# A change to a kernel

A Trainium2 kernel in raw Bass. Each change is traced through the code before it is run; then its result is given, and at the end why.

## The inputs

From the reference program:

~~~python
D_MODEL = 1024
BATCH = 1
SEQ = 2048
DEPTH = 1
CHUNK = 64
Q_BLOCK = 128
HEAD_DIM = 64
D_MIX = D_MODEL
A_HEADS = 8
A_WIDTH = A_HEADS * HEAD_DIM
A_KV_DIM = HEAD_DIM
IDX_HEADS = 4
IDX_DIM = 64
TOPK_MAX = 256
B_HEADS = 8
B_KV_HEADS = 2
B_GROUP = B_HEADS // B_KV_HEADS
B_WIDTH = B_HEADS * HEAD_DIM
WINDOW = 128
WIN_CHUNKS = WINDOW // CHUNK
N_ALIBI = A_HEADS + B_HEADS
ALPHA = (2 * DEPTH) ** 0.25
BETA = (8 * DEPTH) ** -0.25
LN_EPS = 1e-5
SPLITS = (A_WIDTH, A_KV_DIM, A_KV_DIM, A_WIDTH, IDX_HEADS * IDX_DIM, IDX_DIM, IDX_HEADS,
          B_WIDTH, B_KV_HEADS * HEAD_DIM, B_KV_HEADS * HEAD_DIM, B_WIDTH)
IN_COLS = sum(SPLITS)
V_SLICES = (2, 9)
kernel_name = "hybrid_dsa_swa_sink_deepnorm"
_drawn_inputs = setup_inputs
def setup_inputs(seed: int = 0) -> dict:
    key = jax.random.key(seed)
    k_x, k_in, k_out, k_sink, k_g, k_b = jax.random.split(key, 6)
    x = jax.random.normal(k_x, (BATCH, SEQ, D_MODEL), jnp.float32)
    col_scale = np.concatenate([np.full((s,), BETA if i in V_SLICES else 1.0, np.float32)
                                for i, s in enumerate(SPLITS)])
    w_in = (jax.random.normal(k_in, (DEPTH, D_MODEL, IN_COLS), jnp.float32)
            * (D_MODEL ** -0.5) * jnp.asarray(col_scale))
    w_out = jax.random.normal(k_out, (DEPTH, D_MIX, D_MODEL), jnp.float32) * (D_MIX ** -0.5) * BETA
    sinks = jax.random.normal(k_sink, (DEPTH, B_HEADS), jnp.float32) * 0.5
    ln_g = 1.0 + 0.02 * jax.random.normal(k_g, (DEPTH, D_MODEL), jnp.float32)
    ln_b = 0.02 * jax.random.normal(k_b, (DEPTH, D_MODEL), jnp.float32)
    return {"x": x, "w_in": w_in, "w_out": w_out, "sinks": sinks, "ln_g": ln_g, "ln_b": ln_b}
def setup_inputs(seed=0):
    import zlib
    import numpy as np
    out = dict(_drawn_inputs(seed))
    spreads = {}
    factors = {}
    for name, (base, spread) in spreads.items():
        noise = np.random.default_rng([zlib.crc32(name.encode()), seed]).standard_normal(out[name].shape)
        drawn = base * np.exp(spread * noise) if base else spread * noise
        out[name] = __import__('jax').numpy.asarray(drawn.astype(out[name].dtype))
    for name, factor in factors.items():
        out[name] = (out[name] * factor).astype(out[name].dtype)
    return out
~~~

## The kernel

This version passes the check below. Parts that the changes do not touch are left out, as marked.

~~~python
from contextlib import ExitStack
import numpy as np
import concourse.bass as bass
from concourse import mybir
F32 = mybir.dt.float32
F32R = mybir.dt.float32r
BF16 = mybir.dt.bfloat16
I32 = mybir.dt.int32
U16 = mybir.dt.uint16
I16 = mybir.dt.int16
ALU = mybir.AluOpType
ACT = mybir.ActivationFunctionType
AX_X = mybir.AxisListType.X
P = 128
L = 2048
D = 1024
KT = D // P
NB = L // P
NPAIR = NB // 2
HALF = L // 2
H = 8
HD = 64
IH = 4
TOPK = 256
BIG = float(2.0 ** 100)
N_TILES = 20
KEY_TILES = 4
VN = 196
WIN = 192
# ... lines 30 to 38 stand in the diff
X_ITEMS = 2 * KT + 2
def projection_order():
    placed = []
    def put(time, *piece):
        placed.append((time, len(placed), piece))
# ... lines 44 to 84 left out
    end = {place: ended[(*place, 2 * KT - 1)] for place in tiles}
# ... lines 86 to 93 left out
            time = end[tiles[n - 2]] + PROJ["lag_round"]
            put(time, "round_w", *place)
            put(time + 0.5, "split_w", *place)
            put(end[tiles[n - 4]] + 4.0 if n >= 4 else 5.0 + n, "load_w", *place)
# ... lines 98 to 101 left out
    for k in range(KT):
        time = ended[(0, N_TILES - 1, 2 * k + 1)] + 0.05
        put(time + 0.0 if k >= 2 else time - 30.0, "load_x", KT + 2 + k)
        put(time + 0.1, "round_x", KT + 2 + k)
        put(time + 0.2, "split_x", KT + 2 + k)
    for half in range(2):
# ... lines 108 to 113 stand in the diff
INDEX_AT = {0: 6, 7: 7}
MASKS_AT = {b: pair for b, (pair, first, n) in SEARCH_AT.items() if first + n == 32}
WAIT = {"count": 0.072, "turn_a": 1.8, "columns_a": 0.405, "window": 4.6, "scan": 1.875,
        "exp_b": 0.3, "turn_b": 2.34, "mix_b": 0.23, "columns_b": 0.64, "masks": 20,
        "index": 1.54, "dots": 3.3, "sortable": 20.0}
def attention_step(b):
# ... lines 120 to 122 left out
    def search_step():
# ... lines 124 to 161 left out
    total, so_far, placed, order = sum(w for _, w in pieces), 0.0, 0, []
# ... lines 163 to 187 left out
def run_projection(engine_pieces):
    for kind, *what in projection_order():
        if kind in engine_pieces:
            engine_pieces[kind](*what)
def hybrid_kernel(nc, xT, w_tiles, w_norm, w_out, x_res, sinks, ln_g, ln_b, c_ident,
                  c_upper, c_pow, c_extm, c_extk, c_pos, c_bias, c_sel, proj, masks, y_t, out):
    with ExitStack() as ctx:
        def sem(name):
            return ctx.enter_context(nc.semaphore(name))
        def sb(stack, name, shape, dt):
            return stack.enter_context(nc.sbuf_tensor(name, shape, dt))
        psum = ctx.enter_context(nc.psum_tensor("psum", [P, 8, 512], F32))
        vw = sb(ctx, "vw", [P, NB, 200], F32)
        ident = sb(ctx, "ident", [P, P], F32)
# ... lines 202 to 206 left out
        with ExitStack() as topk:
# ... lines 208 to 211 left out
            relu = sb(topk, "relu", [P, IH, 512], F32)
# ... lines 213 to 216 left out
            equal = half_rows[:, :, 0:L]
            rank = score[:, :, :].bitcast(I16)[:, :, L:2 * L]
            with ExitStack() as early:
                x_hi = sb(early, "x_hi", [P, KT, HALF], F32R)
                x_lo = sb(early, "x_lo", [P, KT, HALF], F32R)
# ... lines 222 to 265 stand in the diff
                zb = sb(late, "zb", [P, H], F32)
                ez = sb(late, "ez", [P, H], F32)
                sum_b = sb(late, "sum_b", [P, H], F32)
# ... lines 269 to 274 stand in the diff
            wo_lo = sb(last, "wo_lo", [P, KT, D], F32R)
            yt_raw = sb(last, "yt_raw", [P, 2, KT, P], F32)
            yt_hi = sb(last, "yt_hi", [P, 2, KT, P], F32R)
            yt_lo = sb(last, "yt_lo", [P, 2, KT, P], F32R)
            x_row = sb(last, "x_row", [P, 2, D], F32)
# ... lines 280 to 289 left out
        w_lo_ok = sem("w_lo_ok")
        x_in = [sem(f"x_in{i}") for i in range(4)]
        x_hi_ok = sem("x_hi_ok")
        x_lo_ok = sem("x_lo_ok")
        x_used = sem("x_used")
        tile_mm = sem("tile_mm")
        tile_out = sem("tile_out")
        stored = [sem(f"stored{i}") for i in range(2)]
        norm_mm = sem("norm_mm")
# ... lines 299 to 302 left out
        ki_lo_ok = sem("ki_lo_ok")
# ... lines 304 to 308 left out
        summed = sem("summed")
# ... lines 310 to 316 left out
        sign_accepted = sem("sign_accepted")
        sign_moved = sem("sign_moved")
# ... lines 319 to 325 stand in the diff
        sink_in = sem("sink_in")
# ... lines 327 to 332 stand in the diff
        gate_b_in = sem("gate_b_in")
        mask_in = [sem(f"mask_in{i}") for i in range(2)]
# ... lines 335 to 337 left out
        qa_split = sem("qa_split")
        qb_split = sem("qb_split")
# ... lines 340 to 352 left out
        b_stored = sem("b_stored")
# ... lines 354 to 359 left out
        a_prob = sem("a_prob")
# ... lines 361 to 392 left out
        def x_parts(m):
            if KT <= m < KT + 2:
                ks = slice(4 * (m - KT), 4 * (m - KT) + 4)
# ... lines 396 to 406 left out
        def chunks_before(p):
            return sum(2 * len(chunks(i)) for i in range(1, p))
        def n_dots_to(p, j, c, h):
            return 2 * (chunks_before(p) + j * len(chunks(p)) + c // 512) + h // 2
        def wait_if(engine, s, value):
            if not (isinstance(value, int) and value <= 0):
                engine.wait_ge(s, value)
        def proj_tile(tile, half):
            return proj.rearrange("(t p) n -> t p n", p=P)[bass.ds(tile, 1), :, half * HALF:(half + 1) * HALF] \
# ... lines 416 to 426 stand in the diff
                    sp.wait_ge(w_lo_ok, n - 1)
                sp.dma_start(raw[:, n % 2, :], w_tiles[t]).then_inc(raw_in[n % 2], 16)
            def load_x(m):
                if m >= 4:
                    sp.wait_ge(x_lo_ok, m - 3 if m < KT + 2 else m - 1)
# ... lines 432 to 437 left out
            def load_index(p):
                for i in range(2):
                    sp.wait_ge(stored[i], 16 * (p // 4 * N_TILES // 2 + 1))
                if p > 1:
                    sp.wait_ge(qi_lo_ok, p - 1)
                for r in range(2):
# ... lines 444 to 463 stand in the diff
                for r in range(2):
                    sp.dma_start(qa_raw[HD * r:HD * r + HD, :, :], proj[ROW_QA:ROW_QA + H * HD, P * b:P * b + P]
                                 .rearrange("(h d) t -> d h t", d=HD)).then_inc(qa_in, 16)
# ... lines 467 to 472 stand in the diff
                    sp.dma_start(qb_raw[rows, :, :], proj[ROW_QB:ROW_QB + H * HD, P * b:P * b + P]
# ... lines 474 to 479 stand in the diff
            def store_masks(p):
                sp.wait_ge(mask_ok, p)
                for j in range(2):
                    sp.dma_start(masks[2 * p + j, :, 0:nd(p)], above[:, j, 0:nd(p)]).then_inc(mask_out, 16)
            def load_rows(b):
# ... lines 485 to 488 left out
                             .rearrange("(k p) t -> p k t", p=P)).then_inc(y_in[s], 16)
# ... lines 490 to 497 stand in the diff
            for b in range(NB + 2):
                if 2 <= b < NB:
                    sp.wait_ge(mask_out, 32 * (b // 2))
                    sp.wait_ge(a_used, units_to(b - 2))
                    sp.dma_start(mask[:, b % 2, 0:P * (b + 1)], masks[b, :, 0:P * (b + 1)]) \
# ... lines 503 to 508 left out
                if b in (NB - 1, NB):
                    sp.wait_ge(mask_out, 32 * (NPAIR - 1))
                    for k in range(4 * (b - NB + 1), 4 * (b - NB + 2)):
                        if k >= 2:
                            sp.wait_ge(wo_lo_ok, k - 1)
# ... lines 514 to 519 stand in the diff
                if 0 < b < NB:
                    sp.wait_ge(b_gated, b)
                    load_gate(gate_b, ROW_G + 4 * P, b, gate_b_in)
                if 1 <= b <= NB:
# ... lines 524 to 528 left out
            sp.wait_ge(a_gated, NB)
            sp.wait_ge(a_stored, 16 * NB)
            sp.wait_ge(b_stored, 16 * NB)
            sp.dma_start(gains[:, :], ln_g.broadcast_to([P, D])).then_inc(ln_in, 16)
            sp.dma_start(shifts[:, :], ln_b.broadcast_to([P, D])).then_inc(ln_in, 16)
            for b in range(2, NB):
                load_rows(b)
            for i in range(3):
                sp.wait_ge(out_dma[i], 16 * len(range(i, NB, 3)))
        @block.gpsimd
        def _(pool):
# ... lines 540 to 542 left out
            done = {"w": 0, "x": 0, "keys": 0}
            def split_w(half, t):
# ... lines 545 to 547 left out
                nc.gpsimd.tensor_tensor(w_lo[:, u, :, :].rearrange("p k c -> p (k c)"), raw[:, u, :],
                                        w_hi[:, u, :, :].bitcast(F32).rearrange("p k c -> p (k c)"),
                                        ALU.subtract).then_inc(w_lo_ok, 1)
                done["w"] = n + 1
            def split_x(m):
                if m >= KT + 2:
                    pool.wait_ge(x_hi_ok, m + 1)
                    hi, lo = x_parts(m)
                    nc.gpsimd.tensor_tensor(lo, x_stage(m), hi.bitcast(F32), ALU.subtract).then_inc(x_lo_ok, 1)
                    done["x"] = m + 1
            def split_keys(half):
                pool.wait_ge(ki_hi_ok, half + 1)
                nc.gpsimd.tensor_tensor(ki_lo[:, half * HALF:(half + 1) * HALF], ki_raw[:, :],
                                        ki_hi[:, half * HALF:(half + 1) * HALF].bitcast(F32),
                                        ALU.subtract).then_inc(ki_lo_ok, 1)
                done["keys"] = half + 1
            def split_index(p):
                wait_if(pool, w_lo_ok, done["w"])
                wait_if(pool, x_lo_ok, done["x"])
                wait_if(pool, ki_lo_ok, done["keys"])
                pool.wait_ge(qi_hi_ok, p)
# ... lines 569 to 596 stand in the diff
                nc.gpsimd.tensor_tensor(qb_mix[HD:P, :, :], qb_raw[HD:P, :, :],
                                        qb_mix[HD:P, :, :].bitcast(F32), ALU.subtract).then_inc(qb_split, 1)
            def split_qa(b):
                s = b % 2
# ... lines 601 to 607 stand in the diff
                        .then_inc(pos_ok, 16)
                nc.gpsimd.memset(qa_ext[HD:HD + H, s, :, :].bitcast(F32), 0.0).then_inc(qa_zero, 1)
                pool.wait_ge(qa_round, b + 1)
                nc.gpsimd.tensor_tensor(qa_mix[HD:P, s, :, :], qa_raw[HD:P, :, :],
                                        qa_mix[HD:P, s, :, :].bitcast(F32), ALU.subtract).then_inc(qa_split, 1)
            def store_a(b):
                pool.wait_ge(a_gated, b + 1)
                pool.dma_start(y_t[0:4 * P, P * b:P * b + P].rearrange("(k p) t -> p k t", p=P),
                               yt_a[:, :, :]).then_inc(a_stored, 16)
            def store_b(b):
                pool.wait_ge(b_gated, b + 1)
                pool.dma_start(y_t[4 * P:D, P * b:P * b + P].rearrange("(k p) t -> p k t", p=P),
                               yt_b[:, :, :]).then_inc(b_stored, 16)
            def split_w_out(k):
                if k == 0:
                    pool.wait_ge(qa_split, NB)
# ... lines 624 to 626 left out
            def split_y(b):
                s = b % 2
# ... lines 629 to 635 stand in the diff
                       "split_y": split_y})
            pool.wait_ge(a_gated, NB)
            nc.gpsimd.memset(minus_half[:, :], -0.5).then_inc(setup_pool, 1)
            pool.wait_ge(setup_pool, 5)
            for b in range(NB + 1):
# ... lines 641 to 648 left out
        def _(act):
            done = {"count": 0}
            def copy(dst, src, **kw):
                return nc.scalar.activation(dst, src, ACT.Copy, **kw)
            def round_w(half, t):
# ... lines 654 to 659 left out
            def round_x(m):
# ... lines 661 to 665 left out
            def evacuate(half, t):
# ... lines 667 to 672 left out
            def store(half, t):
# ... lines 674 to 676 left out
            def load_keys(half):
# ... lines 678 to 683 left out
            def leave_norm(b):
# ... lines 685 to 689 left out
            def round_keys(half):
                act.wait_ge(ki_in, 32 * (half + 1))
                copy(ki_hi[:, half * HALF:(half + 1) * HALF], ki_raw[:, :]).then_inc(ki_hi_ok, 1)
            def store_masks(p):
                act.wait_ge(mask_ok, p)
                for j in range(2):
                    act.dma_start(masks[2 * p + j, :, 0:nd(p)], above[:, j, 0:nd(p)]).then_inc(mask_out, 16)
            def search_step(p, i):
# ... lines 698 to 708 left out
                if done["count"] == 1:
                    act.wait_ge(limit_ok, NPAIR - 1)
                act.wait_ge(sign_counted, done["count"])
                nc.scalar.activation(accept[:, 0:1], count[:, 0:1], ACT.Sign, scale=-1.0,
                                     bias=limit[:, p:p + 1]).then_inc(sign_accepted, 1)
                act.wait_ge(sign_accepted, done["count"])
                nc.scalar.activation(u, accept[:, 0:1], ACT.Identity, scale=2.0 ** (30 - i),
                                     bias=u).then_inc(sign_moved, 1)
            def queries(p):
                act.wait_ge(qi_in, 32 * p)
                if p > 1:
                    act.wait_ge(dots, 2 * chunks_before(p))
                copy(qi_split[:, :, :], qi_raw[:, :, :]).then_inc(qi_hi_ok, 1)
            def index_relu(p, j, c, w, h, bank):
                n_dots = n_dots_to(p, j, c, h)
# ... lines 724 to 752 stand in the diff
                if b:
                    act.wait_ge(b_logits, b)
                copy(qb_mix[:, :, :], qb_raw[:, :, :])
                copy(kb_hi[:, :, j0:WIN], kb_raw[:, :, j0:WIN]).then_inc(qb_round, 1)
# ... lines 757 to 768 stand in the diff
                    act.wait_ge(b_max, b + 1)
                    nc.scalar.activation(ez[:, :], zb[:, :], ACT.Exp)
                seen = lb[:, h, HD + j0:HD + WIN]
                last = nc.scalar.activation(seen, seen, ACT.Exp, bias=nmb[:, h:h + 1],
                                            scale=0.125, accum_out=sum_b[:, h:h + 1])
                if h == H - 1:
                    last.then_inc(b_exp, 1)
            def turn_b(b):
# ... lines 777 to 780 left out
                copy(flat(ptb_own[:, :, :]), psum[:, 0:2, :].rearrange("p b n -> p (b n)")).then_inc(b_pt, 1)
            def exp_a(b, kt, g):
# ... lines 783 to 786 left out
                nc.scalar.activation(prob[:, unit % 3, :], psum[:, 4 + unit % 2, :], ACT.Exp,
                                     scale=0.125).then_inc(a_prob, 1)
# ... lines 789 to 802 left out
            run_steps({"queries": queries, "dots": chunk_relu, "exp_b": exp_b,
                       "turn_b": turn_b, "next_b": round_qb, "unit": exp_a, "leave_a": leave_a,
                       "next_a": round_qa, "w_out": round_w_out, "split_y": round_y, "search": search_step})
# ... lines 806 to 814 left out
        def _(pe):
            done = {"dots": 0, "norms": 0}
# ... lines 817 to 845 left out
            def index_dots(p, j, c, w, h0, bank):
                n_dots = n_dots_to(p, j, c, h0)
                if n_dots >= 2:
                    pe.wait_ge(relued, n_dots - 1)
# ... lines 850 to 855 left out
            def early_dots(p, j, c, w, h0):
                if (j, c, h0) == (0, 0, 0):
                    pe.wait_ge(qi_lo_ok, p)
                    pe.wait_ge(ki_lo_ok, 1 + (p >= 4))
                pe.wait_ge(norm_out, done["norms"])
                index_dots(p, j, c, w, h0, 4)
                done["dots"] += 1
            def chunk_dots(p, j, c, w):
                for h0 in (0, 2):
                    index_dots(p, j, c, w, h0, 0)
# ... lines 866 to 874 stand in the diff
                if b - 1 in INDEX_AT:
                    pe.wait_ge(relued, 2 * chunks_before(INDEX_AT[b - 1] + 1))
# ... lines 877 to 880 left out
                for h in range(H):
                    o = psum[:, h // 2, WIN * (h % 2) + j0:WIN * (h % 2) + WIN]
                    pe.matmul(o, qb_mix[:, h, :], kb_hi[:, h // 4, j0:WIN], start=True, stop=False)
                    last = pe.matmul(o, qb_mix[:, h, :], kb_lo[:, h // 4, j0:WIN], start=False, stop=True)
                last.then_inc(b_logits, 1)
# ... lines 886 to 891 stand in the diff
                    pe.wait_ge(b_biased, b + 1)
# ... lines 893 to 897 left out
                for k0 in range(c, min(c + 1024, n_keys), 512):
# ... lines 899 to 901 left out
                    last = pe.matmul(psum[:, bank, 0:w], qa_ext[:, s, h, :], ka_ext[:, s, k0:k0 + w],
                                     start=True, stop=not diag)
                    if diag:
                        last = pe.matmul(psum[:, bank, w - P:w], power[:, h, :], upper[:, 0, :],
                                         start=False, stop=True)
# ... lines 907 to 913 stand in the diff
                                        ident[:, :])
                    if b:
                        last = pe.transpose(psum[:, 2 + h // 4, P * (h % 4):P * (h % 4) + P],
                                            lb[:, h, 0:P], ident[:, :])
                last.then_inc(b_turned, 1)
            def minus_max(b):
                pe.wait_ge(a_neg, b + 1)
                pe.wait_ge(b_pt, b + 1)
                pe.transpose(psum[:, 1, 0:P], neg_max[:, :], ident[:, :]).then_inc(a_negt, 1)
# ... lines 923 to 930 left out
            def unit_logits(b, kt, g):
# ... lines 932 to 936 left out
                ks = slice(P * kt, P * kt + P)
# ... lines 938 to 945 left out
            def unit(b, kt, g):
                u = units_to(b - 1) + 2 * kt + g
                if (kt, g) == (0, 0):
# ... lines 949 to 955 stand in the diff
                    if b:
# ... lines 957 to 962 left out
            def turn_a(b):
                pe.wait_ge(a_outsb, b + 1)
                pe.wait_ge(b_pt, min(b + 2, NB))
                if b + 1 in INDEX_AT:
                    pe.wait_ge(relued, 2 * chunks_before(INDEX_AT[b + 1] + 1))
# ... lines 968 to 1010 left out
        def _(dve):
            v = nc.vector
            done = {"prep": 0, "begun": 0, "count": 0, "sum": 0, "b_step": 0}
            def step(ins):
# ... lines 1015 to 1021 left out
            def index_sum(p, j, c, w, h0):
                n_dots = n_dots_to(p, j, c, h0)
# ... lines 1024 to 1050 left out
            def search_step(p, i):
# ... lines 1052 to 1104 left out
            def split_x(m):
                if m < KT + 2:
                    dve.wait_ge(x_hi_ok, m + 1)
                    hi, lo = x_parts(m)
# ... lines 1109 to 1118 stand in the diff
            step(v.memset(mask[0:HD, 1, P + HD:2 * P], -BIG))
            v.memset(lb[:, :, 0:HD], 0.0)
            v.memset(mb[:, :], 0.0).then_inc(setup_dve, 1)
            def window(b):
# ... lines 1123 to 1125 left out
                    dve.wait_ge(b_turned, b)
                ps = psum[:, 0:4, 0:2 * WIN].rearrange("p b (h j) -> p b h j", h=2)[:, :, :, j0:WIN]
# ... lines 1128 to 1133 stand in the diff
                small(v.tensor_tensor(mb2[:, :], mb[:, :], sink8[:, :], ALU.max))
                small(v.tensor_scalar(nmb[:, :], mb2[:, :], -0.125, None, ALU.mult))
                v.tensor_tensor(zb[:, :], nmb[:, :], sink1[:, :], ALU.add).then_inc(b_max, 1)
            def scan_max(b, h, c):
# ... lines 1138 to 1147 left out
                v.tensor_tensor_reduce(out=junk[:, scan % 2, 0:w], in0=src, in1=mask[:, s, c:c + w],
                                       scale=1.0, scalar=-3.0e38, op0=ALU.add, op1=ALU.max,
# ... lines 1150 to 1154 left out
                if n_keys > 1024:
                    small(v.tensor_tensor(neg_max[:, 0:H], part_max[:, 0, :], part_max[:, 1, :], ALU.max))
                    v.tensor_scalar(neg_max[:, 0:H], neg_max[:, 0:H], -1.0, None, ALU.mult).then_inc(a_neg, 1)
                else:
                    v.tensor_scalar(neg_max[:, 0:H], part_max[:, 0, :], -1.0, None, ALU.mult).then_inc(a_neg, 1)
# ... lines 1160 to 1165 stand in the diff
                v.tensor_tensor(qa_ext[HD:HD + H, s, :, :], psum[0:H, 1, 0:P].unsqueeze(1).broadcast_to([H, H, P]),
                                sel[:, :, :], ALU.mult).then_inc(a_ext, 1)
            def mix_b(b):
# ... lines 1169 to 1171 left out
                v.tensor_tensor(y_b[:, :, :], psum[:, 0, :].rearrange("p (h d) -> p h d", h=H),
                                rec_b[:, :].unsqueeze(2).broadcast_to([P, H, HD]), ALU.mult).then_inc(b_y, 1)
# ... lines 1174 to 1229 left out
def shape_constants():
# ... lines 1231 to 1236 left out
    upper = np.maximum(q[None, :] - q[:, None], 0).astype(np.float32)
    power = np.stack([-2.0 * 8 * 2.0 ** -h * eye for h in range(H)], 1).astype(np.float32)
    upper = upper * slopes[0]
    upper_hi = round12(upper)
    upper = np.stack([upper_hi, upper - upper_hi], 1)
# ... lines 1242 to 1251 left out
    bias = np.where(seen[:, None, :], -sbl[None, :, None] * dist[:, None, :], np.float32(-BIG)).astype(np.float32)
    sel = np.repeat(np.eye(H, dtype=np.float32)[:, :, None], P, 2)
    return dict(c_ident=eye, c_upper=upper, c_pow=power, c_extm=extm,
                c_extk=extk, c_pos=pos, c_bias=bias, c_sel=sel)
def kernel(**inputs):
# ... lines 1257 to 1261 left out
    order = np.r_[1152:1408, 1408:1472, 512:576, 1988:2116, 0:512, 1476:1988, 640:1152, 2244:2756]
# ... lines 1263 to 1265 left out
    arrays = dict(xT=x.T, w_tiles=w_tiles, w_norm=w_norm, w_out=w_out, x_res=x,
                  sinks=np.asarray(inputs["sinks"]), ln_g=np.asarray(inputs["ln_g"]),
                  ln_b=np.asarray(inputs["ln_b"]), **shape_constants())
    arrays = {k: np.ascontiguousarray(a) for k, a in arrays.items()}
    args = {k: nc.dram_tensor(k, a.shape, F32, kind="ExternalInput").ap() for k, a in arrays.items()}
    args["proj"] = nc.dram_tensor("proj", (N_TILES * P, L), F32, kind="Internal").ap()
    args["masks"] = nc.dram_tensor("masks", (NB, P, L), BF16, kind="Internal").ap()
    args["y_t"] = nc.dram_tensor("y_t", (D, L), F32, kind="Internal").ap()
    args["out"] = nc.dram_tensor("out", (1, L, D), F32, kind="ExternalOutput").ap().rearrange("a l d -> (a l) d")
# ... lines 1275 to 1277 left out
~~~

## The check

Each version is built for the chip and then run in the instruction-level simulator with its race detector on. The run must end, and the outputs must be finite and agree with the reference within bounds. A version can fail by a data race, a semaphore race, a deadlock, NaN or inf, wrong values, a read of memory that it has not written, or a refusal by the build. The simulator fills memory that was never written with NaN and refuses most reads of bytes that still belong to an earlier tile.

## Change 1, to the kernel above

~~~diff
--- before.py
+++ after.py
@@ -30,9 +30,7 @@
 ROW_QI, ROW_KI, ROW_KA, ROW_KB, ROW_QA, ROW_QB, ROW_G = 0, 256, 320, 384, 512, 1024, 1536
 ALPHA = 2.0 ** 0.25
 EPS = 1e-5
-PROJ = {"start": 7.0, "index1": 62.0, "index2": 122.0, "index3": 197.0, "index4": 306.0, "index5": 414.0,
-        "pace": 1.25, "step": 0.85, "step_n": 0.27, "order": 4.2, "masks": 3.0, "masks_n": 3.2, "lag_relu": 1.3,
-        "lag_sum": 2.4, "lag_out": 0.3, "lag_round": 0.4, "lag_store": 0.8, "lag_norm": 0.3, "queries": 10.0}
+PROJ = {"keys_a": 440.0, 'start': 6.547, 'index1': 60.738, 'index2': 123.678, 'index3': 197.394, 'index4': 308.652, 'index5': 414.0, 'pace': 1.298, 'step': 0.852, 'step_n': 0.31, 'order': 4.718, 'masks': 4.29, 'masks_n': 3.28, 'lag_relu': 1.254, 'lag_sum': 2.4, 'lag_out': 0.496, 'lag_round': 0.677, 'lag_store': 0.8, 'lag_norm': 0.3, 'queries': 11.126}
 NORMS_AFTER = {(0, 2): (2, 3), (0, 4): (4, 5), (0, 6): (6, 7), (0, 8): (0, 1),
                (1, 2): (8, 9), (1, 4): (10, 11), (1, 6): (12, 13), (1, 8): (14, 15)}
 NORM_ORDER = [b for place in sorted(NORMS_AFTER) for b in NORMS_AFTER[place]]
@@ -108,6 +106,18 @@
         put(end[(half, 2)] + 3.5, "load_keys", half)
         put(end[(half, 2)] + 8.0, "round_keys", half)
         put(end[(half, 2)] + 8.5, "split_keys", half)
+    spare = end[(1, 8)] + 12.0
+    for i in range(2):
+        put(spare + i, "keys_rest", i)
+    ready = PROJ["keys_a"]
+    put(ready, "load_keys_a")
+    for i in range(2):
+        put(ready + 6.0 + 8.0 * i, "round_keys_a", i)
+        put(ready + 6.5 + 8.0 * i, "split_keys_a", i)
+    put(end[(1, N_TILES - 3)] + 5.0, "power")
+    put(end[(1, N_TILES - 3)] + 5.0, "load_qb", 0)
+    put(end[(1, N_TILES - 2)] + 1.5, "round_qb", 0)
+    put(end[(1, N_TILES - 2)] + 2.0, "split_qb", 0)
     return [piece for _, _, piece in sorted(placed)]
 SEARCH_AT = {1: (6, 0, 5), 2: (6, 5, 5), 3: (6, 10, 5), 4: (6, 15, 5), 5: (6, 20, 6), 6: (6, 26, 6),
              8: (7, 0, 6), 9: (7, 6, 6), 10: (7, 12, 5), 11: (7, 17, 5), 12: (7, 22, 5), 13: (7, 27, 5)}
@@ -222,44 +232,36 @@
                 raw = sb(early, "raw", [P, 2, KT * P], F32)
                 w_hi = sb(early, "w_hi", [P, 2, KT, P], F32R)
                 w_lo = sb(early, "w_lo", [P, 2, KT, P], F32R)
+                staged = sb(early, "staged", [P, 2, HALF], F32)
                 wn_hi = sb(early, "wn_hi", [P, KT, VN], F32R)
                 wn_lo = sb(early, "wn_lo", [P, KT, VN], F32R)
-                staged = sb(early, "staged", [P, 2, HALF], F32)
                 ki_raw = sb(early, "ki_raw", [P, HALF], F32)
                 x_raw = sb(early, "x_raw", [P, 2, HALF], F32)
             with ExitStack() as late:
-                qb_raw = sb(late, "qb_raw", [P, H, P], F32)
-                kb_raw = sb(late, "kb_raw", [P, 2, WIN], F32)
-                qb_mix = sb(late, "qb_mix", [P, H, P], F32R)
-                kb_hi = sb(late, "kb_hi", [P, 2, WIN], F32R)
-                kb_lo = sb(late, "kb_lo", [P, 2, WIN], F32R)
                 bias = sb(late, "bias", [P, H, WIN], F32)
                 lb = sb(late, "lb", [P, H, 2 * P], F32)
                 ptb_own = sb(late, "ptb_own", [P, H, P], F32)
                 ptb_prev = sb(late, "ptb_prev", [P, H, P], F32)
-                ka_ext = sb(late, "ka_ext", [P, 2, L], F32R)
-                ka_mix = sb(late, "ka_mix", [P, L], F32R)
+                y_b = sb(late, "y_b", [P, H, HD], F32)
+                gate_b = sb(late, "gate_b", [P, 4, P], F32)
                 qa_raw = sb(late, "qa_raw", [P, H, P], F32)
-                gate_a = sb(late, "gate_a", [P, 4, P], F32)
-                gate_b = sb(late, "gate_b", [P, 4, P], F32)
+                yt_b = sb(late, "yt_b", [P, 4, P], F32)
                 mask = sb(late, "mask", [P, 2, L], BF16)
                 qa_ext = sb(late, "qa_ext", [P, 2, H, P], F32R)
                 qa_mix = sb(late, "qa_mix", [P, 2, H, P], F32R)
+                prob = sb(late, "prob", [P, 3, 512], F32)
+                y_a = sb(late, "y_a", [P, H, HD], F32)
+                qb_raw = sb(late, "qb_raw", [P, H, P], F32)
+                power = sb(late, "power", [P, H, P], F32R)
+                qb_mix = sb(late, "qb_mix", [P, H, P], F32R)
+                out_a = sb(late, "out_a", [65, 2, 512], F32)
+                kb_raw = sb(late, "kb_raw", [P, 2, WIN], F32)
+                kb_hi = sb(late, "kb_hi", [P, 2, WIN], F32R)
                 upper = sb(late, "upper", [P, 2, P], F32R)
-                power = sb(late, "power", [P, H, P], F32R)
+                sel = sb(late, "sel", [H, H, P], BF16)
                 ident4 = sb(late, "ident4", [P, 4, P], BF16)
-                sel = sb(late, "sel", [H, H, P], BF16)
-                prob = sb(late, "prob", [P, 3, 512], F32)
-                out_a = sb(late, "out_a", [65, 2, 512], F32)
-                y_a = sb(late, "y_a", [P, H, HD], F32)
-                y_b = sb(late, "y_b", [P, H, HD], F32)
-                yt_a = sb(late, "yt_a", [P, 4, P], F32)
-                yt_b = sb(late, "yt_b", [P, 4, P], F32)
-                junk = sb(late, "junk", [P, 2, 1024], BF16)
+                neg_max = sb(late, "neg_max", [P, P], F32)
                 part_max = sb(late, "part_max", [P, 2, H], F32)
-                neg_max = sb(late, "neg_max", [P, P], F32)
-                sink8 = sb(late, "sink8", [P, H], F32)
-                sink1 = sb(late, "sink1", [P, H], F32)
                 mb = sb(late, "mb", [P, H], F32)
                 mb2 = sb(late, "mb2", [P, H], F32)
                 nmb = sb(late, "nmb", [P, H], F32)
@@ -269,6 +271,16 @@
                 den_b = sb(late, "den_b", [P, H], F32)
                 rec_b = sb(late, "rec_b", [P, H], F32)
                 rec_a = sb(late, "rec_a", [P, H], F32)
+                yt_a = sb(late, "yt_a", [P, 4, P], F32)
+                gate_a = sb(late, "gate_a", [P, 4, P], F32)
+                junk = sb(late, "junk", [P, 2, 1024], BF16)
+                spare = sb(late, "spare", [P, 40], F32)
+                ka_ext = sb(late, "ka_ext", [P, 2, L], F32R)
+                ka_mix = sb(late, "ka_mix", [P, L], F32R)
+                spare2 = sb(late, "spare2", [P, 64], F32)
+                sink8 = sb(late, "sink8", [P, H], F32)
+                sink1 = sb(late, "sink1", [P, H], F32)
+                kb_lo = sb(late, "kb_lo", [P, 2, WIN], F32R)
         with ExitStack() as last:
             wo_raw = sb(last, "wo_raw", [P, 2, D], F32)
             wo_hi = sb(last, "wo_hi", [P, KT, D], F32R)
@@ -319,7 +331,7 @@
         prep = sem("prep")
         mask_ok = sem("mask_ok")
         mask_out = sem("mask_out")
-        stage_in = [sem(f"stage_in{i}") for i in range(3)]
+        sel_in = sem("sel_in")
         keys_taken = sem("keys_taken")
         late_in = sem("late_in")
         bias_in = sem("bias_in")
@@ -327,6 +339,9 @@
         setup_act = sem("setup_act")
         setup_pool = sem("setup_pool")
         setup_dve = sem("setup_dve")
+        keys_hi = sem("keys_hi")
+        keys_in = sem("keys_in")
+        sink_ok = sem("sink_ok")
         qa_in = sem("qa_in")
         qb_in = sem("qb_in")
         gate_a_in = sem("gate_a_in")
@@ -416,11 +431,13 @@
                 .rearrange("a p n -> p (a n)")
         def flat(t):
             return t.rearrange("p h q -> p (h q)")
+        keys_a_raw = flat(relu)
         x_view = xT.rearrange("(k p) t -> k p t", p=P)
         block = ctx.enter_context(nc.Block())
         @block.sync
         def _(sp):
             sp.dma_start(ident[:, :], c_ident).then_inc(const_in, 16)
+            sp.dma_start(sink1[:, :], sinks.broadcast_to([P, H])).then_inc(sink_in, 16)
             def load_w(half, t):
                 n = half * N_TILES + t
                 if n >= 2:
@@ -444,20 +461,6 @@
                     sp.dma_start(qi_raw[HD * r:HD * r + HD, :, :],
                                  proj[ROW_QI:ROW_QI + IH * HD, 2 * P * p:2 * P * p + 2 * P]
                                  .rearrange("(h d) t -> d h t", d=HD)).then_inc(qi_in, 16)
-            run_projection({"load_w": load_w, "load_x": load_x, "load_index": load_index})
-            for i in range(2):
-                sp.wait_ge(stored[i], 16 * N_TILES)
-            sp.wait_ge(ki_lo_ok, 2)
-            for i, stage in enumerate((qa_raw, qb_raw)):
-                for r in range(2):
-                    sp.dma_start(flat(stage[HD * r:HD * r + HD, :, :]),
-                                 proj[ROW_KA:ROW_KA + HD, HALF * i:HALF * (i + 1)]).then_inc(stage_in[i], 16)
-            sp.dma_start(gate_a[0:H, :, :], c_sel[:, 0:4, :]).then_inc(stage_in[2], 16)
-            sp.dma_start(gate_b[0:H, :, :], c_sel[:, 4:8, :]).then_inc(stage_in[2], 16)
-            sp.dma_start(sink1[:, :], sinks.broadcast_to([P, H])).then_inc(sink_in, 16)
-            sp.dma_start(bias[:, :, :], c_bias).then_inc(bias_in, 16)
-            sp.wait_ge(keys_taken, 2)
-            sp.wait_ge(setup_pool, 3)
             def load_qa(b):
                 if b:
                     sp.wait_ge(qa_split, b)
@@ -467,6 +470,11 @@
             def load_qb(b):
                 if b:
                     sp.wait_ge(qb_split, b)
+                else:
+                    sp.wait_ge(w_lo_ok, 2 * N_TILES)
+                    sp.wait_ge(tile_mm, 2 * N_TILES - 1)
+                    for i in range(2):
+                        sp.wait_ge(stored[i], 16 * (N_TILES // 2 + 6))
                 j0 = HD if b == 0 else 0
                 for r in range(2):
                     rows = slice(HD * r, HD * r + HD)
@@ -474,6 +482,15 @@
                                  .rearrange("(h d) t -> d h t", d=HD)).then_inc(qb_in, 16)
                     sp.dma_start(kb_raw[rows, :, j0:WIN], proj[ROW_KB:ROW_KB + P, P * b - HD + j0:P * b + P]
                                  .rearrange("(g d) t -> d g t", d=HD)).then_inc(qb_in, 16)
+            def load_keys_a():
+                sp.wait_ge(stored[0], 16 * (N_TILES // 2 + 2))
+                sp.wait_ge(summed, 4 * chunks_before(NPAIR - 2))
+                for r in range(2):
+                    sp.dma_start(keys_a_raw[HD * r:HD * r + HD, :], proj[ROW_KA:ROW_KA + HD, :]).then_inc(keys_in, 16)
+            run_projection({"load_w": load_w, "load_x": load_x, "load_index": load_index,
+                            "load_keys_a": load_keys_a, "load_qb": load_qb})
+            sp.wait_ge(tile_mm, 2 * N_TILES)
+            sp.dma_start(bias[:, :, :], c_bias).then_inc(bias_in, 16)
             def load_gate(t, row, b, s):
                 sp.dma_start(t[:, :, :], proj[row:row + 4 * P, P * b:P * b + P]
                              .rearrange("(t p) n -> p t n", p=P)).then_inc(s, 16)
@@ -490,8 +507,11 @@
                 if b >= 2:
                     sp.wait_ge(o_z, b - 1)
                 sp.dma_start(x_row[:, s, :], x_res[P * b:P * b + P, :]).then_inc(row_in[s], 16)
-            load_qb(0)
             load_qa(0)
+            for i in range(2):
+                sp.wait_ge(stored[i], 16 * N_TILES)
+            sp.dma_start(gate_a[0:H, :, :], c_sel[:, 0:4, :]).then_inc(sel_in, 16)
+            sp.dma_start(gate_b[0:H, :, :], c_sel[:, 4:8, :]).then_inc(sel_in, 16)
             sp.wait_ge(setup_act, 1)
             load_gate(gate_b, ROW_G + 4 * P, 0, gate_b_in)
             store_masks(5)
@@ -514,6 +534,8 @@
                         sp.dma_start(wo_raw[:, k % 2, :], w_out[:, k, :]).then_inc(wo_in[k % 2], 16)
                 if b == NB:
                     sp.wait_ge(b_gated, NB)
+                    sp.wait_ge(b_stored, 16 * NB)
+                    sp.wait_ge(qa_split, NB)
                     sp.wait_ge(a_stored, 16 * 2)
                     load_rows(0)
                     load_rows(1)
@@ -569,28 +591,29 @@
                 nc.gpsimd.tensor_tensor(qi_split[HD:P, :, :], qi_raw[HD:P, :, :],
                                         qi_split[HD:P, :, :].bitcast(F32), ALU.subtract).then_inc(qi_lo_ok, 1)
                 pool.wait_ge(qi_lo_ok, p)
-            run_projection({"split_w": split_w, "split_x": split_x, "split_keys": split_keys, "queries": split_index})
-            for i in range(2):
-                pool.wait_ge(stored[i], 16 * N_TILES)
-            pool.wait_ge(ki_lo_ok, 2)
-            for i in range(2):
+            def keys_rest(i):
+                if i == 0:
+                    pool.wait_ge(norm_mm, NB)
                 pool.dma_start(ka_ext[HD:P, i, :], c_extk.bitcast(F32R)).then_inc(late_in, 16)
-                pool.dma_start(qa_ext[HD:P, i, :, :], c_extm.bitcast(F32R)).then_inc(late_in, 16)
-            pool.dma_start(power[:, :, :], c_pow.bitcast(F32R)).then_inc(late_in, 16)
-            pool.dma_start(upper[:, :, :], c_upper.bitcast(F32R)).then_inc(late_in, 16)
-            for i, stage in enumerate((qa_raw, qb_raw)):
-                pool.wait_ge(setup_dve, 1 + i)
-                nc.gpsimd.tensor_tensor(ka_mix[0:HD, HALF * i:HALF * (i + 1)], flat(stage[0:HD, :, :]),
-                                        ka_ext[0:HD, 0, HALF * i:HALF * (i + 1)].bitcast(F32),
+            def load_power():
+                pool.wait_ge(w_lo_ok, 2 * N_TILES)
+                pool.dma_start(power[:, :, :], c_pow.bitcast(F32R)).then_inc(late_in, 16)
+            def split_keys_a(i):
+                wait_if(pool, w_lo_ok, done["w"])
+                wait_if(pool, x_lo_ok, done["x"])
+                wait_if(pool, ki_lo_ok, done["keys"])
+                pool.wait_ge(keys_hi, i + 1)
+                ks = slice(HALF * i, HALF * (i + 1))
+                nc.gpsimd.tensor_tensor(ka_mix[0:HD, ks], keys_a_raw[0:HD, ks], ka_ext[0:HD, 0, ks].bitcast(F32),
                                         ALU.subtract).then_inc(setup_pool, 1)
-            pool.wait_ge(setup_pool, 3)
-            nc.gpsimd.memset(neg_max[:, :], 0.0).then_inc(setup_pool, 1)
-            pool.wait_ge(setup_pool, 4)
+                pool.wait_ge(setup_pool, 2 + i)
             def split_qb(b):
                 j0 = HD if b == 0 else 0
                 pool.wait_ge(qb_round, b + 1)
                 if b:
                     pool.wait_ge(qa_split, b)
+                else:
+                    pool.wait_ge(w_lo_ok, 2 * N_TILES)
                 nc.gpsimd.tensor_tensor(kb_lo[:, :, j0:WIN], kb_raw[:, :, j0:WIN],
                                         kb_hi[:, :, j0:WIN].bitcast(F32), ALU.subtract).then_inc(kb_split, 1)
                 pool.wait_ge(kb_split, b + 1)
@@ -601,7 +624,6 @@
                 if b >= 2:
                     pool.wait_ge(a_used, units_to(b - 2))
                 else:
-                    pool.wait_ge(setup_act, 1)
                     pool.wait_ge(late_in, 16 * 6)
                 if b:
                     pool.dma_start(ka_ext[96:98, s, 0:P * (b + 1)], c_pos[:, L - P * b:L + P].bitcast(F32R)) \
@@ -629,7 +651,16 @@
                 pool.wait_ge(yt_hi_ok, b + 1)
                 nc.gpsimd.tensor_tensor(yt_lo[:, s, :, :], yt_raw[:, s, :, :],
                                         yt_hi[:, s, :, :].bitcast(F32), ALU.subtract).then_inc(yt_lo_ok, 1)
-            split_qb(0)
+            run_projection({"split_w": split_w, "split_x": split_x, "split_keys": split_keys, "queries": split_index,
+                            "keys_rest": keys_rest, "split_keys_a": split_keys_a, "power": load_power,
+                            "split_qb": split_qb})
+            pool.wait_ge(tile_mm, 2 * N_TILES)
+            for i in range(2):
+                pool.dma_start(qa_ext[HD:P, i, :, :], c_extm.bitcast(F32R)).then_inc(late_in, 16)
+            pool.dma_start(upper[:, :, :], c_upper.bitcast(F32R)).then_inc(late_in, 16)
+            pool.wait_ge(qb_split, 1)
+            nc.gpsimd.memset(neg_max[:, :], 0.0).then_inc(setup_pool, 1)
+            pool.wait_ge(setup_pool, 4)
             split_qa(0)
             run_steps({"queries": split_index, "columns_a": store_a, "columns_b": store_b,
                        "next_b": split_qb, "next_a": split_qa, "w_out": split_w_out,
@@ -724,29 +755,20 @@
                 act.wait_ge(dots, n_dots + 1)
                 if n_dots >= 2:
                     act.wait_ge(summed, 2 * (n_dots - 1))
+                if n_dots == 2 * chunks_before(NPAIR - 2):
+                    act.wait_ge(setup_pool, 3)
                 nc.scalar.activation(relu[:, h:h + 2, 0:w], psum[:, bank + h:bank + h + 2, 0:w], ACT.Relu,
                                      scale=IH ** -0.5 * HD ** -0.5).then_inc(relued, 1)
             def chunk_relu(p, j, c, w):
                 for h in (0, 2):
                     index_relu(p, j, c, w, h, 0)
-            run_projection({"round_w": round_w, "round_x": round_x, "evacuate": evacuate, "store": store,
-                            "load_keys": load_keys, "leave_norm": leave_norm, "round_keys": round_keys,
-                            "queries": queries, "relu": lambda p, j, c, w, h: index_relu(p, j, c, w, h, 4),
-                            "search": search_step,
-                            "store_masks": lambda p: store_masks(p) if p < NPAIR - 3 else None})
-            for i, stage in enumerate((qa_raw, qb_raw)):
+            def round_keys_a(i):
                 ks = slice(HALF * i, HALF * (i + 1))
-                act.wait_ge(stage_in[i], 32)
-                copy(ka_ext[0:HD, 0, ks], flat(stage[0:HD, :, :])).then_inc(setup_dve, 1)
-                copy(ka_ext[0:HD, 1, ks], flat(stage[0:HD, :, :]))
-                copy(ka_mix[HD:P, ks], flat(stage[HD:P, :, :])).then_inc(keys_taken, 1)
-            act.wait_ge(stage_in[2], 32)
-            copy(sel[:, 0:4, :], gate_a[0:H, :, :])
-            copy(sel[:, 4:8, :], gate_b[0:H, :, :])
-            for i in range(4):
-                copy(ident4[:, i, :], ident[:, :])
-            act.wait_ge(sink_in, 16)
-            copy(sink8[:, :], sink1[:, :], scale=8.0).then_inc(setup_act, 1)
+                act.wait_ge(keys_in, 32)
+                act.wait_ge(norm_mm, NB)
+                copy(ka_ext[0:HD, 0, ks], keys_a_raw[0:HD, ks]).then_inc(keys_hi, 1)
+                copy(ka_ext[0:HD, 1, ks], keys_a_raw[0:HD, ks])
+                copy(ka_mix[HD:P, ks], keys_a_raw[HD:P, ks]).then_inc(keys_taken, 1)
             def round_qb(b):
                 j0 = HD if b == 0 else 0
                 act.wait_ge(qb_in, 64 * (b + 1))
@@ -757,12 +779,26 @@
             def round_qa(b):
                 s = b % 2
                 act.wait_ge(qa_in, 32 * (b + 1))
+                if b == 0:
+                    act.wait_ge(tile_mm, 2 * N_TILES)
                 if b >= 2:
                     act.wait_ge(a_used, units_to(b - 2))
                 copy(qa_ext[0:HD, s, :, :], qa_raw[0:HD, :, :])
                 copy(qa_mix[:, s, :, :], qa_raw[:, :, :]).then_inc(qa_round, 1)
-            round_qb(0)
+            run_projection({"round_w": round_w, "round_x": round_x, "evacuate": evacuate, "store": store,
+                            "load_keys": load_keys, "leave_norm": leave_norm, "round_keys": round_keys,
+                            "queries": queries, "relu": lambda p, j, c, w, h: index_relu(p, j, c, w, h, 4),
+                            "search": search_step, "round_keys_a": round_keys_a, "round_qb": round_qb,
+                            "store_masks": lambda p: store_masks(p) if p < NPAIR - 3 else None})
+            act.wait_ge(sink_in, 16)
+            copy(sink8[:, :], sink1[:, :], scale=8.0).then_inc(sink_ok, 1)
             round_qa(0)
+            act.wait_ge(sel_in, 32)
+            copy(sel[:, 0:4, :], gate_a[0:H, :, :])
+            copy(sel[:, 4:8, :], gate_b[0:H, :, :])
+            for i in range(4):
+                last = copy(ident4[:, i, :], ident[:, :])
+            last.then_inc(setup_act, 1)
             def exp_b(b, h):
                 j0 = HD if b == 0 else 0
                 if h == 0:
@@ -866,9 +902,6 @@
             run_projection({"product": product, "norm": norm, "dots": early_dots})
             pe.wait_ge(norm_out, NB)
             pe.wait_ge(tile_out, 2 * N_TILES)
-            pe.wait_ge(setup_act, 1)
-            pe.wait_ge(late_in, 16 * 6)
-            pe.wait_ge(setup_pool, 3)
             def window_logits(b):
                 j0 = HD if b == 0 else 0
                 pe.wait_ge(qb_split, b + 1)
@@ -886,6 +919,9 @@
             def max_logits(b, h, c):
                 s = b % 2
                 n_keys = P * (b + 1)
+                if (b, h, c) == (0, 0, 0):
+                    pe.wait_ge(late_in, 16 * 6)
+                    pe.wait_ge(keys_taken, 2)
                 if (h, c) == (0, 0):
                     pe.wait_ge(qa_round, b + 1)
                     pe.wait_ge(qa_zero, b + 1)
@@ -907,7 +943,7 @@
                 last.then_inc(a_scan, 1)
             def turn_b(b):
                 pe.wait_ge(b_exp, b + 1)
-                pe.wait_ge(setup_dve, 3)
+                pe.wait_ge(setup_dve, 1)
                 pe.wait_ge(a_scanned, scans_to(b))
                 for h in range(H):
                     last = pe.transpose(psum[:, h // 4, P * (h % 4):P * (h % 4) + P], lb[:, h, P:2 * P],
@@ -949,7 +985,9 @@
                     if b >= 2:
                         pe.wait_ge(mask_in[b % 2], 16 * (b // 2))
                     else:
-                        pe.wait_ge(setup_dve, 3)
+                        pe.wait_ge(setup_dve, 1)
+                        pe.wait_ge(setup_act, 1)
+                        pe.wait_ge(setup_pool, 3)
                     pe.wait_ge(qa_split, b + 1)
                     pe.wait_ge(a_ext, b + 1)
                     unit_logits(b, 0, 0)
@@ -1109,10 +1147,9 @@
                     v.tensor_tensor(lo, x_stage(m), hi.bitcast(F32), ALU.subtract).then_inc(x_lo_ok, 1)
             run_projection({"split_x": split_x, "sum": index_sum, "sortable": sortable, "search": search_step,
                             "masks": make_masks})
+            dve.wait_ge(tile_mm, 2 * N_TILES)
             for i in range(2):
                 dve.wait_ge(stored[i], 16 * N_TILES)
-            dve.wait_ge(late_in, 16 * 6)
-            dve.wait_ge(setup_act, 1)
             v.memset(mask[:, 0, 0:P], 0.0)
             step(v.memset(mask[:, 1, 0:2 * P], 0.0))
             v.memset(mask[0:HD, 0, HD:P], -BIG)
@@ -1128,6 +1165,7 @@
                 four = lambda t, j: t[:, :, :].rearrange("p (b h) j -> p b h j", h=2)[:, :, :, j + j0:j + WIN]
                 if b == 0:
                     dve.wait_ge(bias_in, 16)
+                    dve.wait_ge(sink_ok, 1)
                 v.tensor_tensor(four(lb, HD), ps, four(bias, 0), ALU.add).then_inc(b_biased, 1)
                 dve.wait_ge(b_biased, b + 1)
                 small(v.tensor_reduce(mb[:, :], lb[:, :, HD + j0:HD + WIN], AX_X, ALU.max))
@@ -1160,6 +1198,9 @@
             def minus_max(b):
                 s = b % 2
                 dve.wait_ge(b_exp, b + 1)
+                if b == 0:
+                    dve.wait_ge(setup_act, 1)
+                    dve.wait_ge(setup_pool, 4)
                 small(v.tensor_tensor(den_b[:, :], sum_b[:, :], ez[:, :], ALU.add))
                 small(v.reciprocal(rec_b[:, :], den_b[:, :]))
                 dve.wait_ge(a_negt, b + 1)
~~~

### Trace

1. Hunks in order.
- `PROJ` gets new times and `keys_a`.
- `projection_order` gains `keys_rest`, `load_keys_a`, `round_keys_a`, `split_keys_a`, `power`, and `load_qb`, `round_qb`, `split_qb` for block 0.
- `early` moves `staged`. `late` is reordered with two spare buffers.
- `stage_in` becomes `sel_in`; `keys_hi`, `keys_in` and `sink_ok` are new.
- `keys_a_raw` is a flat view of `relu`.
- SP, Pool and ACT move their key, sink, sel and ident4 setup. PE and DVE waits are split up, and the `setup_dve` target falls from 3 to 1.
- At `b == NB`, SP waits also on `b_stored` and `qa_split`.

2. Byte offsets from the common base of `early` and `late`.
- Early: `x_hi` 0-32768, `x_lo` to 65536, `raw` to 73728, `w_hi` to 81920, `w_lo` to 90112, `staged` to 98304, `wn_hi` to 104576, `wn_lo` to 110848, `ki_raw` to 114944, `x_raw` to 123136.
- Late over `x_hi`: `bias` 0, `lb` 6144, `ptb_own` 14336, `ptb_prev` 18432, `y_b` 22528, `gate_b` 24576, `qa_raw` 26624, `yt_b` 30720-32768.
- Late over `x_lo`: `mask`, `qa_ext`, `qa_mix`, `prob`, `y_a`, ending at 65536.
- `qb_raw` is raw slot 0 and `power` raw slot 1. `qb_mix` is w_hi slot 0 and `out_a` w_hi slot 1.
- `kb_raw`, `kb_hi` and `upper` fill w_lo slot 0 (81920-86016).
- `sel`, `ident4`, `neg_max`, `part_max` and nine small tiles reach 89952. `yt_a` crosses into `staged`; `gate_a`, `junk` and 160 spare bytes end at 98304.
- `ka_ext` is 98304-114688, `ka_mix` to 122880, spare to 123136. `sink8`, `sink1` and `kb_lo` lie beyond `early`, ending at 124736.
The old late sum was 124320, so growth is 416 bytes. The grand total depends on left-out allocations and cannot be formed.

3. Can the sink load at the very start hit an early buffer? `sink1` starts past 123136, so no. `window(0)` reads `sink8` and `sink1` after `sink_ok`, which follows `sink_in` on ACT.

4. Key load into `relu`. KA rows 320-383 are in tile 2, so half 1 is n=22. The even stores 0..22 number 12, and `16 * (N_TILES // 2 + 2)` is 192. With the two-slot staging those stores cannot overlap on one semaphore, assuming the left-out `evacuate` guards its slot. Taking 512-wide chunks, pairs 1..5 have 1+2+2+3+3=11 per block, so `chunks_before(6)` is 22. That makes 44 dot steps and 88 sums, equal to `4 * chunks_before(NPAIR - 2)`. All reads of `relu` by the sums are finished. Another use of `relu` in left-out lines cannot be excluded.

5. Who overwrites the keys next? The first ReLU of pair 6 has n_dots=44 and meets `act.wait_ge(setup_pool, 3)`. The old code reached 3 after one left-out increment and two splits. The new splits wait for 2 and 3, so the count is kept.

6. `round_keys_a` writes over `wn_*`, `ki_raw` and `x_raw`. `norm_mm` NB frees the norm weights. `keys_in` follows summed 88, hence dots for p≥4, hence `ki_lo_ok` 2, so Pool has finished with `ki_raw`. Tile 22 stored means that all of half 1's x splits happened, which frees `x_raw`.

7. Does `keys_rest` DMA over `ki_raw` while Pool still reads it? It sits after tile (1,8) and waits for `norm_mm` NB. The last norms follow (1,8). Index 4, at 308.652, needs `ki_lo_ok` 2 on PE, and Pool's `split_index(4)` waits on its completed keys. Tile (1,8) would have to end before about 300 for this argument to fail; index 5, at 414, still runs within half 1. The exact time is in left-out lines, but at roughly 11 to 12 µs per tile, tile 28 ends near 350. The order appears to hold.

8. `load_power` waits `w_lo_ok` 40. `split_w` of n=39 is placed at end(37)+1.177 and the load at end(37)+5. Pool therefore issues the split first: no self-deadlock, and both raw slots are dead.

9. `load_qb(0)` waits `w_lo_ok` 40 and `tile_mm` 39, so tile 38, the last user of w_lo slot 0 and w_hi slot 0, is complete. Stored 256 per parity covers n=0..31, which includes rows 384-511 and 1024-1535 and, for `load_qa(0)`, rows 512-1023. ACT's `qb_mix` and `kb_hi` inherit that order through `qb_in` 64. `kb_lo` is outside `early`.

10. Can these in-order streams lock? `load_keys_a` at 440 needs index-5 sums begun at 414, about 12 dot steps at 1.3. `load_qb` needs tile 38, whose weights were loaded long before. A lock would need `load_qb` ahead of `load_keys_a` on SP while ACT already stands in `round_keys_a` before the evacuations of tile 37 or so. With tile 37 ending after 440, SP takes the keys first. The computed ends are left out, so this stays a residual risk.

11. After projection. SP's `bias` and `qa_raw`, Pool's `qa_ext` and `upper`, ACT's `qa_ext` and `qa_mix`, and DVE's `mask` and `lb` all follow `tile_mm` 40. `gate_a` over `staged` follows both `stored` at 320; `junk` does too on DVE. `sel` and `ident4` in w_lo slot 1 come after `round_qa(0)`'s `tile_mm` wait.

12. PE waits moved. `late_in` gets 2+1+2+1=6 DMAs, matching `16 * 6`. `max_logits(0,0,0)` takes that, `keys_taken` 2, `qa_round` and `qa_zero`. `ka_mix` and `ident4` are first needed in `unit`, which has `setup_pool` 3 and `setup_act` 1. `window_logits(0)` needs only `qb_split` and free banks, covered by `norm_out` and `tile_out`.

13. Does DVE write `neg_max[:, 0:H]` before Pool's memset? Its new `setup_pool` 4 wait comes only in `minus_max`, after that write. However, Pool waits `setup_pool` 4 before `split_qa(0)`, whose `qa_zero` gates PE's first `max_logits`, which gates the scan. The chain orders memset before write. The later wait protects nothing further.

14. `setup_dve` now has only the DVE increment, and the printed waits ask for 1. A left-out wait for 3 would hang; none is visible.

15. The `last` buffers: `x_row` spans 98304-106496 and `yt_raw` 73728-81920 from the `topk` base. The `topk` size is left out. The added waits on `yt_b` and `qa_raw` match a base near 73728, putting `x_row` exactly over `gate_b`, `qa_raw`, `yt_b`, which are then covered by `b_gated`, `qa_split` and `b_stored`. `mask` and `qa_ext`, still live, begin right after it.

16. Legality: copies to F32R and BF16 by ACT, Pool subtracts in SBUF only, and no new PSUM operand. `flat(relu)` rearranges the tensor without a slice; whether the handle allows that is builder behaviour not visible here.

17. Weighing: no printed line shows a fault. The riskiest new access is the key DMA into `relu`, closed by `sp.wait_ge(summed, 4 * chunks_before(NPAIR - 2))` and by the ACT wait on `setup_pool` 3. What remains is a schedule lock, left-out aliasing, or the space total. The forecast is a pass.

Verdict before the run: it passes the check (chance of passing: 79 in 100).

### Result

The version passed the check. It also gave the right result on a Trainium2 chip.

## Why change 1 passed

A near version failed with a data race:

~~~text
RaceCondition: Single-core race (core 0)
WRITE(x_row) without proper synchronization with prior op READ(mask) which is PE instruction #5128, but this WRITE is only synchronized with PE instructions through #5122. The current op is SDMA packets on HWDGE queue of SP (qSPDynamicHW) engines 0,1,2,3,4,5,6,7,8,9,10,11,12,13,14,15 (#237 on engine 0).
Prior Instruction I-10775 :  PE Matmult wait:S[a_prob]>=250 out=[dt.float32@psum_set+2560:[[4096, 128], [1, 512]]] in=[dt.bfloat16@ident4_set:[[512, 128], [1, 512]], dt.bfloat16@mask_set+2688:[[4096, 128], [1, 128]]] start_tensor_calc=True stop_tensor_calc=False tile_size=(128, 128) tile_position=(0, 0) 
[cut]
~~~

From that version to this one (the hunks that bear on the fault; 3 others are left out):

~~~diff
--- before.py
+++ after.py
@@ -246,17 +243,17 @@
                 ptb_own = sb(late, "ptb_own", [P, H, P], F32)
                 ptb_prev = sb(late, "ptb_prev", [P, H, P], F32)
-                gate_a = sb(late, "gate_a", [P, 4, P], F32)
+                y_b = sb(late, "y_b", [P, H, HD], F32)
                 gate_b = sb(late, "gate_b", [P, 4, P], F32)
+                qa_raw = sb(late, "qa_raw", [P, H, P], F32)
+                yt_b = sb(late, "yt_b", [P, 4, P], F32)
                 mask = sb(late, "mask", [P, 2, L], BF16)
                 qa_ext = sb(late, "qa_ext", [P, 2, H, P], F32R)
                 qa_mix = sb(late, "qa_mix", [P, 2, H, P], F32R)
                 prob = sb(late, "prob", [P, 3, 512], F32)
-                out_a = sb(late, "out_a", [65, 2, 512], F32)
                 y_a = sb(late, "y_a", [P, H, HD], F32)
-                y_b = sb(late, "y_b", [P, H, HD], F32)
                 qb_raw = sb(late, "qb_raw", [P, H, P], F32)
                 power = sb(late, "power", [P, H, P], F32R)
                 qb_mix = sb(late, "qb_mix", [P, H, P], F32R)
-                qa_raw = sb(late, "qa_raw", [P, H, P], F32)
+                out_a = sb(late, "out_a", [65, 2, 512], F32)
                 kb_raw = sb(late, "kb_raw", [P, 2, WIN], F32)
                 kb_hi = sb(late, "kb_hi", [P, 2, WIN], F32R)
@@ -538,4 +535,6 @@
                 if b == NB:
                     sp.wait_ge(b_gated, NB)
+                    sp.wait_ge(b_stored, 16 * NB)
+                    sp.wait_ge(qa_split, NB)
                     sp.wait_ge(a_stored, 16 * 2)
                     load_rows(0)
~~~

The easiest place to break is the early load of the final rows. At `b == NB` SP calls `load_rows(0)` and `load_rows(1)`, which write `x_row` while attention block 15 still runs. Rule, from the code and message: bytes under `x_row` may belong only to tiles whose last use those waits cover.

`x_row` starts 98304 bytes into `last`. Taking the `topk` part as 73728 bytes (inferred), it covers late offsets 24576 to 32768.

In the near version, `gate_b` ended at 26624 and `mask` began there, so `x_row` overlapped `mask`. The message shows it: WRITE(x_row) against a PE READ of `mask_set+2688`. That is slot 1, column 640, kt 5; `a_prob>=250` fits block 15, whose units start at 240. `b_gated` says nothing of those reads.

Here `gate_b`, `qa_raw` and `yt_b` fill 24576 to 32768, and `mask` starts at 32768. `sp.wait_ge(b_gated, NB)` covers `gate_b`; the added `sp.wait_ge(b_stored, 16 * NB)` and `sp.wait_ge(qa_split, NB)` cover Pool's last uses of `yt_b` and `qa_raw`.

In the kernel before the change, the same range held `lb`, `ptb_own` and the start of `ptb_prev`, all window-path tiles, likely finished by `b_gated`.

The trace in hindsight. Step 15 decided it: it put `x_row` exactly on `gate_b`, `qa_raw` and `yt_b`, with `mask` just after, and named the three waits. The near message supports its inferred 73728 base. Step 17, however, ranked the key load into `relu` as riskiest and left this aliasing as a residue.

The late offsets, the 416-byte growth, 88 sums, 192 and 256 on `stored`, and 6 `late_in` loads recount correctly.

Step 7 rested on guessed tile times ("ends near 350"); steps 4, 10, 14 and 15 leaned on left-out lines. The pass settles, for the simulator, the feared lock, the space total, a hidden `setup_dve` wait for 3 and the `flat(relu)` view.

To carry over. When tiles are reordered in memory that a later phase reuses, add up both layouts in bytes and, for each early write of the later phase, check that its waits cover the last use of every tile now beneath it.
